# A change to a kernel

A Trainium2 kernel in Tile. Each change is traced through the code before it is run; then its result is given, and at the end why.

## The reference

~~~python
import math
import jax, jax.numpy as jnp
from jax import lax
import numpy as np
D_MODEL = 1024
BATCH = 1
SEQ = 1024
DEPTH = 2
D_BRANCH = D_MODEL
S5_GROUP = 16
S5_GROUPS = D_BRANCH // S5_GROUP
S5_STATE = 64
S5_DT_MIN = 1e-3
S5_DT_MAX = 1e-1
POOL_WINDOWS = (2, 4, 8, 16)
POOL_GROUP = D_BRANCH // len(POOL_WINDOWS)
CONV_EXPAND = 2
D_CONV = CONV_EXPAND * D_MODEL
CONV_WIDTH = 3
N_EVEN = (DEPTH + 1) // 2
N_ODD = DEPTH // 2
RMS_EPS = 1e-6
kernel_name = "hybrid_s5_pool_shortconv_trunk"
def rmsnorm(x, g):
    xf = x.astype(jnp.float32)
    return xf * lax.rsqrt(jnp.mean(xf * xf, axis=-1, keepdims=True) + RMS_EPS) * g
def _cmul(ar, ai, br, bi):
    return ar * br - ai * bi, ar * bi + ai * br
def _scan_combine(e1, e2):
    a1r, a1i, b1r, b1i = e1
    a2r, a2i, b2r, b2i = e2
    ar, ai = _cmul(a2r, a2i, a1r, a1i)
    br, bi = _cmul(a2r, a2i, b1r, b1i)
    return ar, ai, br + b2r, bi + b2i
def s5_mixer(u, a_re, a_im, log_dt, b_re, b_im, c_re, c_im, d_skip, w_glu, b_glu):
    f32 = jnp.float32
    bsz, seq, _ = u.shape
    u = u.astype(f32)
    ug = u.reshape(bsz, seq, S5_GROUPS, S5_GROUP)
    dt = jnp.exp(log_dt.astype(f32))[:, None]
    lam_re = a_re.astype(f32)
    lam_im = a_im.astype(f32)
    mag = jnp.exp(lam_re * dt)
    ang = lam_im * dt
    lb_re = mag * jnp.cos(ang)
    lb_im = mag * jnp.sin(ang)
    den = lam_re * lam_re + lam_im * lam_im
    f_re = ((lb_re - 1.0) * lam_re + lb_im * lam_im) / den
    f_im = (lb_im * lam_re - (lb_re - 1.0) * lam_im) / den
    bb_re, bb_im = _cmul(f_re[..., None], f_im[..., None],
                         b_re.astype(f32), b_im.astype(f32))
    bu_re = jnp.einsum('blgh,gph->blgp', ug, bb_re)
    bu_im = jnp.einsum('blgh,gph->blgp', ug, bb_im)
    a_r = jnp.broadcast_to(lb_re, (1, seq) + lb_re.shape)
    a_i = jnp.broadcast_to(lb_im, (1, seq) + lb_im.shape)
    _, _, s_re, s_im = lax.associative_scan(
        _scan_combine, (a_r, a_i, bu_re, bu_im), axis=1)
    y = (jnp.einsum('blgp,ghp->blgh', s_re, c_re.astype(f32))
         - jnp.einsum('blgp,ghp->blgh', s_im, c_im.astype(f32)))
    y = y.reshape(bsz, seq, D_BRANCH) + d_skip * u
    y = jax.nn.gelu(y)
    z = y @ w_glu + b_glu
    val, gate = jnp.split(z, 2, axis=-1)
    return val * jax.nn.sigmoid(gate)
def pool_mixer(u, w_pool, scale):
    bsz, seq, _ = u.shape
    uf = u.astype(jnp.float32)
    cs = jnp.cumsum(uf, axis=1)
    pos = jnp.arange(seq)
    pooled = []
    for gi, w in enumerate(POOL_WINDOWS):
        c = cs[..., gi * POOL_GROUP:(gi + 1) * POOL_GROUP]
        shifted = jnp.pad(c, ((0, 0), (w, 0), (0, 0)))[:, :seq]
        count = jnp.minimum(pos + 1, w).astype(jnp.float32)[:, None]
        pooled.append((c - shifted) / count)
    diff = jnp.concatenate(pooled, axis=-1) - uf
    diff = diff.reshape(bsz, seq, len(POOL_WINDOWS), POOL_GROUP)
    out = jnp.einsum('blgc,gcd->blgd', diff, w_pool).reshape(bsz, seq, D_BRANCH)
    return out * scale
def short_conv_mixer(h, w_in, conv_w, conv_b, w_out):
    z = h @ w_in
    x_in, b_gate, c_gate, g = jnp.split(z, 4, axis=-1)
    v = c_gate * x_in
    conv = lax.conv_general_dilated(
        v, conv_w.astype(v.dtype)[:, None, :], window_strides=(1,),
        padding=[(CONV_WIDTH - 1, 0)], dimension_numbers=('NWC', 'WIO', 'NWC'),
        feature_group_count=D_CONV) + conv_b
    y = b_gate * conv * jax.nn.silu(g)
    return y @ w_out
def setup_inputs(seed: int = 0) -> dict:
    key = jax.random.key(seed)
    ks = jax.random.split(key, 24)
    f32 = jnp.float32
    nrm = lambda k, shape, s: jax.random.normal(k, shape, f32) * s
    x = jax.random.normal(ks[0], (BATCH, SEQ, D_MODEL), f32)
    norm_g = 1.0 + nrm(ks[1], (DEPTH, D_MODEL), 0.02)
    final_g = 1.0 + nrm(ks[2], (D_MODEL,), 0.02)
    ev_w_in = nrm(ks[3], (N_EVEN, D_MODEL, 4 * D_BRANCH), D_MODEL ** -0.5)
    ev_w_out = nrm(ks[4], (N_EVEN, 2 * D_BRANCH, D_MODEL), (2 * D_BRANCH) ** -0.5)
    n_idx = jnp.arange(S5_STATE, dtype=f32)
    s5_a_re = -0.5 + nrm(ks[5], (N_EVEN, S5_GROUPS, S5_STATE), 0.01)
    s5_a_im = math.pi * n_idx + nrm(ks[6], (N_EVEN, S5_GROUPS, S5_STATE), 0.01)
    s5_log_dt = jax.random.uniform(ks[7], (N_EVEN, S5_GROUPS), f32,
                                   math.log(S5_DT_MIN), math.log(S5_DT_MAX))
    bs = (2.0 * S5_GROUP) ** -0.5
    cscale = (2.0 * S5_STATE) ** -0.5
    s5_b_re = nrm(ks[8], (N_EVEN, S5_GROUPS, S5_STATE, S5_GROUP), bs)
    s5_b_im = nrm(ks[9], (N_EVEN, S5_GROUPS, S5_STATE, S5_GROUP), bs)
    s5_c_re = nrm(ks[10], (N_EVEN, S5_GROUPS, S5_GROUP, S5_STATE), cscale)
    s5_c_im = nrm(ks[11], (N_EVEN, S5_GROUPS, S5_GROUP, S5_STATE), cscale)
    s5_d = nrm(ks[12], (N_EVEN, D_BRANCH), 1.0)
    s5_w_glu = nrm(ks[13], (N_EVEN, D_BRANCH, 2 * D_BRANCH), D_BRANCH ** -0.5)
    s5_b_glu = nrm(ks[14], (N_EVEN, 2 * D_BRANCH), 0.01)
    pool_w = nrm(ks[15], (N_EVEN, len(POOL_WINDOWS), POOL_GROUP, POOL_GROUP), POOL_GROUP ** -0.5)
    pool_scale = 1.0 + nrm(ks[16], (N_EVEN, D_BRANCH), 0.02)
    sc_w_in = nrm(ks[17], (N_ODD, D_MODEL, 4 * D_CONV), D_MODEL ** -0.5)
    sc_conv_w = nrm(ks[18], (N_ODD, CONV_WIDTH, D_CONV), CONV_WIDTH ** -0.5)
    sc_conv_b = nrm(ks[19], (N_ODD, D_CONV), 0.01)
    sc_w_out = nrm(ks[20], (N_ODD, D_CONV, D_MODEL), D_CONV ** -0.5)
    return {"x": x, "norm_g": norm_g, "final_g": final_g,
            "ev_w_in": ev_w_in, "ev_w_out": ev_w_out,
            "s5_a_re": s5_a_re, "s5_a_im": s5_a_im, "s5_log_dt": s5_log_dt,
            "s5_b_re": s5_b_re, "s5_b_im": s5_b_im, "s5_c_re": s5_c_re, "s5_c_im": s5_c_im,
            "s5_d": s5_d, "s5_w_glu": s5_w_glu, "s5_b_glu": s5_b_glu,
            "pool_w": pool_w, "pool_scale": pool_scale,
            "sc_w_in": sc_w_in, "sc_conv_w": sc_conv_w, "sc_conv_b": sc_conv_b,
            "sc_w_out": sc_w_out}
def reference(x, norm_g, final_g, ev_w_in, ev_w_out, s5_a_re, s5_a_im, s5_log_dt,
              s5_b_re, s5_b_im, s5_c_re, s5_c_im, s5_d, s5_w_glu, s5_b_glu,
              pool_w, pool_scale, sc_w_in, sc_conv_w, sc_conv_b, sc_w_out):
    out_dtype = x.dtype
    h_res = x.astype(jnp.float32)
    for layer in range(DEPTH):
        h = rmsnorm(h_res, norm_g[layer])
        if layer % 2 == 0:
            i = layer // 2
            z = h @ ev_w_in[i]
            u_a, g_a, u_b, g_b = jnp.split(z, 4, axis=-1)
            y_a = s5_mixer(u_a, s5_a_re[i], s5_a_im[i], s5_log_dt[i], s5_b_re[i], s5_b_im[i],
                           s5_c_re[i], s5_c_im[i], s5_d[i], s5_w_glu[i], s5_b_glu[i])
            y_b = pool_mixer(u_b, pool_w[i], pool_scale[i])
            y = jnp.concatenate([y_a * jax.nn.silu(g_a), y_b * jax.nn.silu(g_b)], axis=-1)
            h_res = h_res + y @ ev_w_out[i]
        else:
            i = layer // 2
            h_res = h_res + short_conv_mixer(h, sc_w_in[i], sc_conv_w[i], sc_conv_b[i], sc_w_out[i])
    return rmsnorm(h_res, final_g).astype(out_dtype)
_drawn_inputs = setup_inputs
def setup_inputs(seed=0):
    import zlib
    import numpy as np
    out = dict(_drawn_inputs(seed))
    spreads = {}
    factors = {'final_g': 21.608,
     's5_a_re': 64.0,
     's5_a_im': 41.392,
     's5_log_dt': 41.808,
     's5_b_re': 58.168,
     's5_b_im': 57.584,
     's5_c_re': 58.336,
     's5_c_im': 58.912,
     's5_b_glu': 157.475,
     'pool_scale': 53.423,
     'sc_conv_b': 25.352,
     's5_d': 2.812}
    for name, (base, spread) in spreads.items():
        noise = np.random.default_rng([zlib.crc32(name.encode()), seed]).standard_normal(out[name].shape)
        drawn = base * np.exp(spread * noise) if base else spread * noise
        out[name] = __import__('jax').numpy.asarray(drawn.astype(out[name].dtype))
    for name, factor in factors.items():
        out[name] = (out[name] * factor).astype(out[name].dtype)
    return out
~~~

## The kernel

This version passes the check below. Parts that the changes do not touch are left out, as marked.

~~~python
import math
from contextlib import ExitStack
import concourse.bass as bass
import concourse.tile as tile
from concourse import mybir
from concourse._compat import with_exitstack
F32 = mybir.dt.float32
F32R = mybir.dt.float32r
I32 = mybir.dt.int32
AF = mybir.ActivationFunctionType
ALU = mybir.AluOpType
P = 128
T = 1024
# ... lines 14 to 22 left out
def trunk(ctx: ExitStack, tc: tile.TileContext, a: dict, out: bass.AP):
# ... lines 24 to 27 left out
    wp = ctx.enter_context(tc.tile_pool(name="wp", bufs=2))
# ... lines 29 to 32 left out
    V, A, G, PE, S = nc.vector, nc.scalar, nc.gpsimd, nc.tensor, nc.sync
    LD = nc.scalar
    ctr = [0]
    def slot(tag, shape, dtype=F32):
        ctr[0] += 1
        return sp.tile(shape, dtype, tag=tag, name=f"{tag}_{ctr[0]}")
# ... lines 39 to 42 left out
    g1, g2, gf, psc, bval, bgate = (vec[:, i * 8 : i * 8 + 8] for i in range(6))
    cw = [vec[:, 48 + 16 * i : 64 + 16 * i] for i in range(3)]
    cb = vec[:, 96:112]
    def acc_tile():
        ctr[0] += 1
        return ps_acc.tile([P, T], F32, tag="acc", name=f"acc_{ctr[0]}")
# ... lines 49 to 52 left out
    def act_slot(k, shape):
        ctr[0] += 1
        return ap_.tile(shape, F32R, tag=f"a{k}", name=f"a{k}_{ctr[0]}")
# ... lines 56 to 59 left out
    def split_to(h, l, src, scale=None, e=None):
        if scale is None:
            A.activation(h, src, AF.Copy)
            (e or V).tensor_tensor(out=l, in0=src, in1=h, op=ALU.subtract)
        else:
            A.activation(h, src, AF.Copy, scale=scale)
            V.scalar_tensor_tensor(out=l, in0=src, scalar=scale, in1=h, op0=ALU.mult, op1=ALU.subtract)
# ... lines 67 to 70 left out
    def load(u):
        ctr[0] += 1
        u.raw = wp.tile([P, T], F32, tag="raw", name=f"raw_{ctr[0]}")
        LD.dma_start(u.raw[:, : u.cols], u.src)
    def wsplit(u):
        ctr[0] += 1
        u.hi = wp.tile([P, T], F32R, tag="whi", name=f"whi_{ctr[0]}")
        u.lo = wp.tile([P, T], F32R, tag="wlo", name=f"wlo_{ctr[0]}")
        c = u.cols
        split_to(u.hi[:, :c], u.lo[:, :c], u.raw[:, :c])
    def mm_k(u, acc, k, first, last, parts, wk=None):
        h, l = parts
        wk = k if wk is None else wk
        w1 = u.hi[:, wk * P : wk * P + P]
        w2 = u.lo[:, wk * P : wk * P + P]
# ... lines 86 to 104 left out
    def at(d, s, f):
        d.setdefault(s, []).append(f)
    def rms_work(sums_of, dst, n):
        nb = n // P
        def small():
            sums = sums_of()
# ... lines 111 to 133 left out
    rs = {}
# ... lines 135 to 158 left out
    LR = slot("LR", [P, 2, NG, 8])
# ... lines 160 to 177 left out
    def tt(e, o, x, y, op):
        e.tensor_tensor(out=o, in0=x, in1=y, op=op)
# ... lines 180 to 220 left out
    def s5_tables():
# ... lines 222 to 225 left out
        work = [w[:, i] for i in range(17, 21)]
# ... lines 227 to 242 left out
        A.activation(cs, ab, AF.Sin, bias=half_pi, scale=-1.0)
# ... lines 244 to 352 left out
    def s5_step(i, odd):
# ... lines 354 to 357 left out
        sh, tmp = [P, 2, 8, n], {}
# ... lines 359 to 374 left out
    def y_prep(k):
# ... lines 376 to 387 left out
        for ri in range(2):
            A.activation(Sq[64 * ri : 64 * ri + 64], s5["W"][p0, ri, g0 : g0 + 8], AF.Copy)
# ... lines 390 to 395 left out
    def y_work(k):
        def piece(q):
# ... lines 398 to 403 left out
            for i in range(4):
                g = 4 * q + i
                PE.matmul(ps[:, i * P : i * P + P], lhsT=Mi[:, 8 * (k % 2) + g], rhs=U[:, g], start=True, stop=False)
                PE.matmul(ps[:, i * P + 1 : i * P + P], lhsT=Mo[:, g], rhs=Sq[:, g, 0 : NC - 1], start=False, stop=True)
            A.activation(w, ps, AF.Square, scale=math.sqrt(0.044715))
            V.scalar_tensor_tensor(out=w, in0=w, scalar=1.0, in1=ps, op0=ALU.add, op1=ALU.mult)
            A.activation(w, w, AF.Tanh, scale=math.sqrt(2.0 / math.pi))
# ... lines 411 to 417 left out
    def evac_ua(m):
        def f(u):
            t = slot("t0", [P, T])
            tt(V, t, u.acc, rs["t"], ALU.mult)
            S.dma_start(ud[m].rearrange("p j c -> p (j c)"), t)
        return f
    def silu2(g, acc, th=None):
        th = acc if th is None else th
        tt(V, g, acc, rs["t"], ALU.mult)
        A.activation(th, g, AF.Tanh, scale=0.5)
        V.scalar_tensor_tensor(out=g, in0=th, scalar=1.0, in1=g, op0=ALU.add, op1=ALU.mult)
    def evac_ga(m):
        def f(u):
            g = slot(f"t{m % 2}", [P, T])
            silu2(g, u.acc)
            if m == 6:
                rs["sga"] = g
            else:
                S.dma_start(sgad[m], g)
# ... lines 437 to 443 left out
    def evac_ub(m):
        gi, kk = m // 2, m % 2
        def f(u):
            w = 2 << gi
            x = slot(f"t{kk}", [P, T])
            tt(V, x, u.acc, rs["t"], ALU.mult)
            cur = x
            for lv in range(gi + 1):
                o = slot(f"t{2 + lv % 2}", [P, T])
                shift_add(o, cur, 1 << lv)
                cur = o
            p = slot("t4", [P, T])
            V.scalar_tensor_tensor(out=p, in0=cur, scalar=1.0 / w, in1=x, op0=ALU.mult, op1=ALU.subtract)
            iv = invc[:, 16 * gi : 16 * gi + 16].rearrange("p (j c) -> p j c", c=2)
            pb, xb, cbk = blk(p), blk(x), blk(cur)
            tt(V, pb[:, :, 0:2], cbk[:, :, 0:2], iv, ALU.mult)
            tt(V, pb[:, :, 0:2], pb[:, :, 0:2], xb[:, :, 0:2], ALU.subtract)
            if kk == 0:
                pl["h"] = slot("td0", [P, 2, T], F32R)
                pl["l"] = slot("td1", [P, 2, T], F32R)
            split_to(pl["h"][:, kk], pl["l"][:, kk], p)
        return f
    def evac_gb(m):
        def f(u):
            g = slot(f"t{5 + m % 2}", [P, T])
            silu2(g, u.acc, slot("t7", [P, T]))
            pl["g", m % 2] = g
        return f
    def mm_pool(u, work):
        u.accs = []
        for d in range(2):
            acc = acc_tile()
# ... lines 476 to 479 left out
        def f(u):
            for d in range(2):
                m = 2 * gi + d
                y = slot("t8" if d == 0 else "t4", [P, T])
                V.scalar_tensor_tensor(out=y, in0=u.accs[d], scalar=psch[:, m : m + 1], in1=pl["g", d],
                                       op0=ALU.mult, op1=ALU.mult)
                S.dma_start(ybd[m], y)
        return f
    D_ = {}
    def fetch(name, m, tags, src):
        def f():
            t = D_[name, m] = slot(tags[m % len(tags)], [P, T])
            LD.dma_start(t, src(m))
        return f
    def evac_fb(m):
        def f(u):
            x = D_["x", m]
            tt(V, x, u.acc, x, ALU.add)
            S.dma_start(hpd[m], x)
        return f
    HB = ("LR", "C1", "B1", "B2", "C2", "t8", "K", "t7")
    H0, H1 = slice(0, 512), slice(512, T)
    PARTS = {1: ("A11", "B11"), 6: ("S2", "T2"), 7: ("S3", "T3"), 5: ("S1", "T1"),
             2: ("A12", "B21"), 4: ("A22", "T4"), 3: ("S4", "B22")}
    ORDER = (1, 6, 7, 5, 2, 4, 3)
    op_ = {}
    def op_tiles(name):
        if name in ("B11", "T2"):
            if name == "B11":
# ... lines 509 to 514 stand in the diff
            i = 2 * ("T3", "T1", "T4", "B22").index(name)
            op_[name] = (act_slot(i, [P, 4, 512]), act_slot(i + 1, [P, 4, 512]))
    def op_split(name, k, src, scale=None, e=None):
        if k == 0:
            op_tiles(name)
        h, l = op_[name]
        split_to(h[:, k], l[:, k], src, scale, e)
    wring, bring = [0], [0, [None] * 3, None]
    class Pair:
        def __init__(self, i, src, name, out, late, fetch=None):
            self.i, self.src, self.name, self.out, self.late, self.fetch = i, src, name, out, late, fetch
            self.bank, self.w, self.done = {}, {}, set()
        def load(self):
            self.raw = []
            for j in range(2):
                ctr[0] += 1
                t = slot(f"t{j}", [P, T]) if self.i % 2 else wp.tile([P, T], F32, tag="raw", name=f"raw_{ctr[0]}")
                LD.dma_start(t, self.src[j])
                self.raw.append(t)
            r0, r1 = self.raw
            self.a = {"A11": r0[:, H0], "A12": r0[:, H1], "A21": r1[:, H0], "A22": r1[:, H1]}
        def sums(self, i):
            if i not in (6, 7, 3):
                return
            a = self.a
            if i == 6:
                st = slot(f"t{2 + self.i % 2}", [P, 2, 512])
                a["S1"], a["S2"] = st[:, 0], st[:, 1]
                tt(G, a["S1"], a["A21"], a["A22"], ALU.add)
                tt(G, a["S2"], a["S1"], a["A11"], ALU.subtract)
            elif i == 7:
                a["S3"] = a["A11"]
                tt(G, a["S3"], a["A11"], a["A21"], ALU.subtract)
            else:
                a["S4"] = a["S2"]
                tt(G, a["S4"], a["A12"], a["S2"], ALU.subtract)
        def split(self, i):
            ctr[0] += 1
            t = wp.tile([P, 2, 512], F32R, tag=("whi", "wlo")[wring[0] % 2], name=f"ws_{ctr[0]}")
            wring[0] += 1
            self.w[i] = t
            split_to(t[:, 0], t[:, 1], self.a[PARTS[i][0]])
        def mm(self, i):
            r = bring[0] % 6
            if r < 3:
                bring[1][r] = acc_tile()
            j, half = bring[2][bring[0]] if bring[0] < 6 else (r % 3, r // 3)
            bank = self.bank[i] = bring[1][j][:, (H0, H1)[half]]
            bring[0] += 1
            h, l = op_[PARTS[i][1]]
            w = self.w[i]
            for k in range(4):
                w1, w2 = w[:, 0, k * P : k * P + P], w[:, 1, k * P : k * P + P]
                for j, (wt, x) in enumerate(((w1, h), (w1, l), (w2, h))):
                    PE.matmul(bank, lhsT=wt, rhs=x[:, k], start=k == 0 and j == 0, stop=k == 3 and j == 2)
        def post(self, i):
            bk = self.bank[i]
            if i == 1:
                self.o = [self.out(0), None]
                A.activation(self.o[0][:, H0], bk, AF.Copy)
            elif i == 6:
                tt(V, self.o[0][:, H1], self.o[0][:, H0], bk, ALU.add)
                if 2 in self.done:
                    self.first()
            elif i == 2:
                if 6 in self.done:
                    self.first()
            elif i == 7:
                self.o[1] = self.out(1)
                tt(V, self.o[1][:, H0], self.o[0][:, H1], bk, ALU.add)
            elif i == 5:
                tt(V, self.o[1][:, H1], self.o[1][:, H0], bk, ALU.add)
                tt(V, self.o[0][:, H1], self.o[0][:, H1], bk, ALU.add)
            elif i == 4:
                tt(V, self.o[1][:, H0], self.o[1][:, H0], bk, ALU.add)
                if self.fetch:
                    self.fetch()
            else:
                tt(V, self.o[0][:, H1], self.o[0][:, H1], bk, ALU.add)
            self.done.add(i)
# ... lines 595 to 613 stand in the diff
            if t + 2 < n:
                seq[t + 2][0].split(seq[t + 2][1])
            if t + 4 < n:
                seq[t + 4][0].sums(seq[t + 4][1])
            if t:
                q, j = seq[t - 1]
                later += q.post(j)
            for f in tail.get(t - n + 7, []):
                f()
            for f in later[:2]:
                f()
# ... lines 625 to 632 stand in the diff
        return lambda: seq[-1][0].post(seq[-1][1])
# ... lines 634 to 641 stand in the diff
            t = slot(HB[m] if j else ("t9", "t6")[m % 2], [P, T])
            if j:
                D_["ya", m] = t
            return t
        def fetch():
            D_["sga", m] = slot(f"t{4 + m % 2}", [P, T])
            LD.dma_start(D_["sga", m], sgad[m])
        def late(o):
            s, y = D_["sga", m], o[1]
            return [
                lambda: A.activation(o[0], o[0], AF.Tanh, bias=bgh[:, m : m + 1], scale=0.5),
                lambda: V.scalar_tensor_tensor(out=s, in0=o[0], scalar=1.0, in1=s, op0=ALU.add, op1=ALU.mult),
                lambda: V.scalar_tensor_tensor(out=y, in0=y, scalar=bval[:, m : m + 1], in1=s,
                                               op0=ALU.add, op1=ALU.mult),
            ]
        return Pair(m, (glu[8 + m], glu[m]), ("glu", m), out, late, fetch)
    ss2 = {}
    def evac_fa(m):
        def f(u):
            x = D_["hp", m]
            h = D_["h", m] = slot(HB[m], [P, T])
            tt(V, h, u.acc, x, ALU.add)
            S.dma_start(hrd[m], h)
            if m == 0:
                ss2["a"] = slot("t6", [P, T])
                A.activation(ss2["a"], h, AF.Square)
            else:
                q = slot(f"t{4 + m % 2}", [P, T])
                A.activation(q, h, AF.Square)
                tt(G, ss2["a"], ss2["a"], q, ALU.add)
        return f
    def fa_half(m, hs):
        u, x = units[idx["fa", m]], D_["hp", m]
        if hs is H0:
            D_["h", m] = slot(HB[m], [P, T])
            if m == 6:
                ss2["q"] = slot("t9", [P, 2, 512])
        h, q = D_["h", m], ss2["q"][:, m % 2]
        tt(V, h[:, hs], u.acc[:, hs], x[:, hs], ALU.add)
        A.activation(q, h[:, hs], AF.Square)
        if hs is H1:
            S.dma_start(hrd[m], h)
    def ss_half(m, hs):
        tt(V, ss2["a"][:, hs], ss2["a"][:, hs], ss2["q"][:, m % 2], ALU.add)
    def mm_halves(hs):
        def f(u, work):
            places = spread(work, 15)
            us = [units[idx["fa", m]] for m in (6, 7)]
            for i, u in enumerate(us):
                if hs is H0:
                    u.acc = acc_tile()
                for k in range(NK):
                    if i or k:
                        for g in next(places):
                            g()
                    h, l = act[k]
                    w1, w2 = u.hi[:, k * P : k * P + P], u.lo[:, k * P : k * P + P]
                    for j, (w, x) in enumerate(((w1, h), (w1, l), (w2, h))):
                        PE.matmul(u.acc[:, hs], lhsT=w, rhs=x[:, hs], start=k == 0 and j == 0, stop=k == NK - 1 and j == 2)
        return f
    H_ = {}
    def x_pair(i):
        def late(v):
            H_["t"] = [None, None]
            c = H_["c"]
            def start(j):
                t = H_["t"][j] = slot(HB[2 + j], [P, T])
                n = 2 * i + j
                A.activation(t, v[j], AF.Identity, bias=cb[:, n : n + 1], scale=cw[2][:, n : n + 1])
            def tap(j, s):
                n = 2 * i + j
                t, w = H_["t"][j], cw[2 - s][:, n : n + 1]
                tb, vb = blk(t), blk(v[j])
                V.scalar_tensor_tensor(out=t[:, s * P :], in0=v[j][:, : T - s * P], scalar=w, in1=t[:, s * P :],
                                       op0=ALU.mult, op1=ALU.add)
                V.scalar_tensor_tensor(out=tb[:, 0:s, 1:], in0=vb[:, 8 - s :, 0 : P - 1], scalar=w, in1=tb[:, 0:s, 1:],
                                       op0=ALU.mult, op1=ALU.add)
            return [lambda: tt(G, v[1], v[1], c[1], ALU.mult), lambda: tt(V, v[0], v[0], c[0], ALU.mult),
                    lambda: start(0), lambda: tap(0, 1), lambda: tap(0, 2),
                    lambda: start(1), lambda: tap(1, 1), lambda: tap(1, 2)]
        return late
    def g_pair(i):
        def late(g):
            def one(j):
                th = slot(f"t{4 + j}", [P, T])
                A.activation(th, g[j], AF.Tanh, scale=0.5)
                V.scalar_tensor_tensor(out=g[j], in0=th, scalar=1.0, in1=g[j], op0=ALU.add, op1=ALU.mult)
                tt(G, H_["t"][j], H_["t"][j], g[j], ALU.mult)
            return [lambda: one(0), lambda: None, lambda: one(1)]
        return late
    def b_pair(i):
        def late(b):
            def one(j):
                tt(V, b[j], b[j], H_["t"][j], ALU.mult)
                S.dma_start(y2d[2 * i + j], b[j])
            return [lambda: one(0), lambda: one(1)]
        return late
    SC = (("c", 32, lambda i: lambda o: [], ("t9", HB[0])), ("x", 0, x_pair, ("t6", HB[1])),
          ("g", 48, g_pair, (HB[4], HB[5])), ("b", 16, b_pair, (HB[6], HB[7])))
    def sc_pair(i, j):
        key, base, kind, tags = SC[j]
        def out(r):
            if r == 0:
                H_[key] = [None, None]
            t = H_[key][r] = slot(tags[r], [P, T])
            return t
        return Pair(4 * i + j, (scin[base + 2 * i], scin[base + 2 * i + 1]), (key, i), out, kind(i))
    J_ = {"T": {}, "o": {}, "w": {}, "raw": {}, "h": {}, "bank": {}, "ring": 0, "acc": [None] * 3}
    JT = (1, 5, 7, 6, 4, 2, 3)
    JO = {0: (HB[0], HB[1]), 1: (HB[4], HB[5]), 2: (HB[2], HB[3]), 3: (HB[6], HB[7])}
    def y2_load(o, n0, n, hs):
        S.dma_start(o, y2d[n0 : n0 + n, :, hs].rearrange("n p t -> p n t"))
    def x_load(k, hs):
        if "x" not in J_:
            J_["x"] = slot("big", [P, 8, T])
        y2_load(J_["x"][:, 2 * k : 2 * k + 2, hs], 2 * k, 2, hs)
    def b21_load(k):
        y2_load(J_["x"][:, 2 * k : 2 * k + 2, H1], 8 + 2 * k, 2, H0)
# ... lines 760 to 777 left out
        A.activation(t, t, AF.Copy, scale=-1.0)
    def plus(t, src):
        G.dma_start(t, src, accum_op=ALU.add)
# ... lines 781 to 801 left out
            t = wp.tile([P, T], F32, tag="raw", name=f"raw_{ctr[0]}")
# ... lines 803 to 817 left out
            h = wp.tile([P, T], F32R, tag="whi", name=f"whi_{ctr[0]}")
            l = wp.tile([P, T], F32R, tag="wlo", name=f"wlo_{ctr[0]}")
# ... lines 820 to 827 left out
    def j_mm(t, mid):
# ... lines 829 to 832 left out
        bank = J_["bank", t] = J_["acc"][r % 3][:, (H0, H1)[r // 3]][:, : c.stop - c.start]
        J_["ring"] += 1
        wh, wl = J_["w", min(t, 24 + t % 4)]
        for n in range(8):
# ... lines 837 to 839 left out
            w1, w2 = wh[:, n * P : n * P + P], wl[:, n * P : n * P + P]
# ... lines 841 to 867 left out
        A.activation(o, o, AF.Copy, scale=gf[:, 2 * p + 1 : 2 * p + 2])
# ... lines 869 to 878 left out
    def j_rms(c, last):
        def sums():
            if "rs" not in J_:
                J_["rs"] = slot("rs", [P, T])
            return [J_["ss"][:, c]] + ([J_["sq"]] if last else [])
# ... lines 884 to 893 left out
    win, wout, glu, scin, scout, pw = a["win"], a["wout"], a["glu"], a["scin"], a["scout"], a["pw"]
# ... lines 895 to 911 left out
    for m in range(8):
        add(("fb", m), Unit(wout[8 + m], mm_full, evac_fb(m),
                            fetch=fetch("x", m, ("t9", "rs", "t0"), lambda m: a["xT"][m])))
    glu_pairs = [glu_pair(m) for m in range(8)]
    for m in range(8):
        half = {6: H0, 7: H1}.get(m)
        add(("fa", m), Unit(wout[m], mm_halves(half) if half else mm_full, None if half else evac_fa(m),
                            fetch=fetch("hp", m, ("t2", "t3"), lambda m: hpd[m]) if m < 7 else None))
    sc_pairs = [sc_pair(i, j) for i in range(8) for j in range(4)]
    s5["U"] = {}
    odd_work, even_work = [], []
    def w_alloc():
        s5["W"] = slot("big", [P, 2, 32, NC])
        odd_work.extend(s5_step(i, True) for i in range(4))
        even_work.extend(s5_step(i, False) for i in range(4))
    def at_mid(s, work):
        mids.setdefault(s, []).extend(work)
# ... lines 929 to 932 left out
    for k in range(8):
# ... lines 934 to 937 left out
        if k % 2 == 0:
            o = [lambda k=k, i=i: odd_work[k // 2 - 1][i]() for i in range(4)] if k else [lambda: None] * 4
            at_mid(s, [t[0], x[0], t[1], x[1], *n, o[0], t[2], *b])
        else:
            at_mid(s, [t[0], o[1], x[0], t[1], o[2], x[1], *n, t[2], o[3], *b])
    at_mid(9, x_work(7))
    at_mid(10, [lambda i=i: odd_work[3][i]() for i in range(4)])
    for i, m in enumerate((("gb", 6), ("gb", 7), ("ga", 2), ("ga", 3))):
        at_mid(idx[m], [lambda i=i, j=j: even_work[i][j]() for j in range(4)])
# ... lines 947 to 949 left out
    def c2_load():
        s5["C2"] = slot("C2", [P, NG, NH])
        S.dma_start(s5["C2"], a["cswap"])
        ts(G, s5["C2"], s5["C2"], -1.0, ALU.mult)
    ysteps = [idx["ga", 3] + i for i in range(4)] + [idx["fb", 1] + i for i in range(4)]
    at(pre, 11, c2_load)
    for k in range(8):
# ... lines 957 to 959 left out
        at_mid(ysteps[k], y_work(k))
        if k != 3:
            at(pre, ysteps[k] + 1, lambda k=k: y_store(k))
    def yb_load(k):
        h, l = act_tiles(k)
        D_["yb", k] = l.bitcast(F32)
        S.dma_start(D_["yb", k], ybd[k])
    def yb_split(k):
        split_to(*act[k], D_["yb", k])
    def y_load(ks):
        for k in ks:
            D_["y", k] = slot(HB[k], [P, T])
            S.dma_start(D_["y", k], yd[k].rearrange("p j c -> p (j c)"))
    def tmps():
        D_["tmp"] = [slot(f"t{4 + i}", [P, 2, 512]) for i in range(2)]
    def tmp(k):
        return D_["tmp"][k // 2][:, k % 2]
    def y_ops(k):
        y0, y1 = D_["y", k], D_["y", k + 4]
        return [
            lambda: (op_split("B11", k, y0[:, H0], 0.5), tt(G, tmp(k), y1[:, H1], y0[:, H1], ALU.subtract)),
            lambda: (op_split("B21", k, y1[:, H0], 0.5), tt(V, y0[:, H0], y0[:, H0], tmp(k), ALU.add)),
            lambda: (op_split("T2", k, y0[:, H0], 0.5), tt(G, y0[:, H1], y1[:, H1], y0[:, H0], ALU.subtract)),
            lambda: tt(G, y1[:, H0], y1[:, H0], y0[:, H0], ALU.subtract),
        ]
    def next_ya(ks):
        for k in ks:
            h, l = act_tiles(k)
            split_to(h, l, D_["ya", k], 0.25)
    g7 = idx["fb", 0] - 1
    at_mid(g7, [lambda k=k: (yb_load(k), yb_split(k - 3) if k > 2 else None) for k in range(7)])
    at(post, g7, lambda: (yb_load(7), mi_load(2), S.dma_start(sgad[6], rs["sga"]), y_store(3), [yb_split(k) for k in range(4, 8)]))
# ... lines 992 to 994 left out
    at(pre, f7 - 2, tmps)
    for k in range(4):
        at_mid(f7 - 2 + k // 2, [lambda k=k, i=i: y_ops(k)[i]() for i in range(4)])
    at(pre, f7, lambda: (glu_pairs[0].load(), glu_pairs[1].load()))
    at(post, f7, lambda: begin_pairs(glu_pairs, "glu"))
    glu_work = {0: [lambda: units[f7].evac(units[f7])]}
    for k in range(4):
        at(glu_work, k // 2, lambda k=k: op_split("T3", k, tmp(k), 0.5))
        at(glu_work, 2 + k // 2, lambda k=k: op_split("T1", k, D_["y", k][:, H1], 0.5))
        at(glu_work, 4 + k // 2, lambda k=k: op_split("T4", k, D_["y", k + 4][:, H0], 0.5))
        at(glu_work, 7 + k // 2, lambda k=k: op_split("B22", k, D_["y", k + 4][:, H1], 0.5))
    fa0 = idx["fa", 0]
    def first_of(s):
        load(units[s])
        load(units[s + 1])
    glu_tail = {1: [lambda: first_of(fa0)], 4: [lambda: next_ya((0, 1))], 5: [lambda: wsplit(units[fa0]), lambda: next_ya((2, 3))]}
    f6, f7a = idx["fa", 6], idx["fa", 7]
    def h_part(k, hs, gain=True, e=V):
        h, r = D_["h", k][:, hs], rs["t"][:, hs]
        if gain:
# ... lines 1015 to 1024 stand in the diff
                h_part(k, H0)
# ... lines 1026 to 1077 stand in the diff
               4: [lambda: [jb_split(1, n) for n in range(4)], lambda: jw_load(5)],
               5: [lambda: jw_split(0), lambda: [jb_split(1, n) for n in range(4, 8)], lambda: jw_load(3),
                   lambda: jw_load(6), lambda: jw_load(7), lambda: jw_sum(4)]}
    j_pre, j_mid = {}, {}
    NS = 32
    for w in range(1, 28):
        at(j_pre, {26: 18, 27: 20}.get(w, w - 1), lambda w=w: jw_split(w))
    for x in range(6):
        i = JT[x + 1]
        for n in range(8):
            if x == 0:
                at(j_pre, n // 2, lambda i=i, n=n: jb_sum(i, n, V))
            at(j_pre, 4 * x + n // 2, lambda i=i, n=n: jb_split(i, n))
    for x in (1, 2):
        for n in range(8):
            at(j_pre, 4 * x + n // 2 - 1, lambda i=JT[x + 1], n=n: jb_sum(i, n, V))
    for k in range(4):
# ... lines 1095 to 1098 left out
    for p in range(4):
# ... lines 1100 to 1109 left out
        at(j_pre, 22 + p, lambda p=p: j_sq(p, H0))
    rH, rQ = j_rms(H0, False), [j_rms(at_q(q), True) for q in range(2)]
    j_mid[26] = {4: [rH[0]]}
    j_mid[27] = {7: [rH[1]]}
    for m in range(8):
        at(j_pre, 28 + m // 2, lambda m=m: j_norm(m, H0, G if m % 2 else V))
# ... lines 1116 to 1120 left out
    def norm_q(q):
        c = at_q(q)
        j_norm(6, c, V, True)
        for m, e in ((7, G), (0, V), (1, V), (2, G), (3, V), (4, V), (5, G)):
            j_norm(m, c, e)
    at(j_pre, 31, lambda: norm_q(0))
    xs = slot("big", [P, NK, T])
    for i in range(3):
        ctr[0] += 1
        u = units[i]
        if i < 2:
            u.raw = wp.tile([P, T], F32, tag="raw", name=f"raw_{ctr[0]}")
            u.hi = wp.tile([P, T], F32R, tag="whi", name=f"whi_{ctr[0]}")
            u.lo = wp.tile([P, T], F32R, tag="wlo", name=f"wlo_{ctr[0]}")
        else:
            u.raw, u.hi, u.lo = slot("t0", [P, T]), slot("t1", [P, T], F32R), slot("td1", [P, T], F32R)
    def x_in(k, n0=0, n1=T):
        S.dma_start(xs[:, k, n0:n1], a["xT"][k, :, n0:n1])
    def w_in(i, c0, c1):
        S.dma_start(units[i].raw[:, c0:c1], win[i, :, c0:c1])
    def x_split(k, n0=0, n1=T):
        h, l = act_tiles(k) if n0 == 0 else act[k]
        g = g1[:, k : k + 1]
        A.activation(h[:, n0:n1], xs[:, k, n0:n1], AF.Copy, scale=g)
        V.scalar_tensor_tensor(out=l[:, n0:n1], in0=xs[:, k, n0:n1], scalar=g, in1=h[:, n0:n1],
                               op0=ALU.mult, op1=ALU.subtract)
    def w_split(i, c0, c1):
        u = units[i]
        split_to(u.hi[:, c0:c1], u.lo[:, c0:c1], u.raw[:, c0:c1])
    ssq = slot("t8", [P, T])
    def sq_x(k):
        if k == 0:
            A.activation(ssq, xs[:, k], AF.Square)
        else:
            q = slot(f"t{6 + k % 2}", [P, T])
            A.activation(q, xs[:, k], AF.Square)
            tt(V, ssq, ssq, q, ALU.add)
    warm = cp.tile([P, 1], F32, name="warm")
    A.activation(warm, ones[:, 0:1], AF.Tanh)
    wps = aux_tile()
    for i in range(14):
        PE.matmul(wps[:, 0:P], lhsT=ones, rhs=ones, start=True, stop=True)
# ... lines 1163 to 1193 left out
    for i in range(3, 5):
        load(units[i])
    ts(V, psch, psc, 0.5, ALU.mult)
    ts(V, bgh, bgate, 0.5, ALU.mult)
    for i in range(3):
        units[i].acc = acc_tile()
    rs["t"] = slot("rs", [P, T])
    s5_tables()
    rw = rms_work(lambda: [ssq], lambda: rs["t"], T)
    order = [(k, i) for k in range(6) for i in range(3)] + [(k, i) for i in range(3) for k in (6, 7)]
    for k, i in order:
        if (k, i) == (6, 0):
            rw[0]()
        elif (k, i) == (6, 1):
            wsplit(units[3])
        elif (k, i) == (7, 1):
            rw[1]()
            A.activation(warm, ones[:, 0:1], AF.Tanh)
        mm_k(units[i], units[i].acc, k, k == 0, k == NK - 1, act[k])
    def steps(s0, s1, first, early=False):
        for s in range(s0, s1):
            u = units[s]
            if s == s0 and early:
                first()
            if s + 1 < s1:
                wsplit(units[s + 1])
            if s + 2 < s1:
                load(units[s + 2])
            if u.fetch:
                u.fetch()
            if s == s0:
                if not early:
                    first()
            elif units[s - 1].evac:
                units[s - 1].evac(units[s - 1])
            for f in pre.get(s, []):
                f()
            u.mm(u, mids.get(s, []))
            for f in post.get(s, []):
# ... lines 1233 to 1239 stand in the diff
        for k in range(5, 8):
            for f in late[:3] if k == 7 else []:
# ... lines 1242 to 1248 stand in the diff
            j_post(t - 1)
        else:
            late = end2()
        for f in j_pre.get(t, []):
            f()
        if t in (1, 2):
            late[t - 1]()
        j_mm(t, j_mid.get(t, {}))
    j_post(NS - 1)
    for f in j_pre[NS] + rQ[1]:
        f()
    norm_q(1)
def kernel(**inputs):
    import numpy as np
    import concourse.bacc as bacc
    from concourse.bass_utils import run_bass_kernel_spmd
    x = {k: np.asarray(v) for k, v in inputs.items()}
# ... lines 1266 to 1294 left out
    arrays = {
# ... lines 1296 to 1306 left out
        "glu": units_of(x["s5_w_glu"][0]),
# ... lines 1308 to 1313 left out
    aps = {k: nc.dram_tensor(f"in_{k}", v.shape, mybir.dt.from_np(v.dtype), kind="ExternalInput").ap()
           for k, v in arrays.items()}
    out = nc.dram_tensor("out_t", (NK, P, T), F32, kind="ExternalOutput").ap()
# ... lines 1317 to 1321 left out
~~~

## The check

Each version is built for the chip and then run in the instruction-level simulator with its race detector on. The run must end, and the outputs must be finite and agree with the reference within bounds. A version can fail by a data race, a semaphore race, a deadlock, NaN or inf, wrong values, a read of memory that it has not written, or a refusal by the build. The simulator fills memory that was never written with NaN and refuses most reads of bytes that still belong to an earlier tile. Tile gives a tile its slot at its first write; tiles of one tag take their slots in the order in which the code first writes them, while other ready work may be reordered; a deadlock over slots is found when the kernel is built.

## Change 1, to the kernel above

~~~diff
--- before.py
+++ after.py
@@ -509,6 +509,8 @@
                 op_["big"] = slot("big", [P, 4, 4, 512], F32R)
             i = 0 if name == "B11" else 2
             op_[name] = (op_["big"][:, i], op_["big"][:, i + 1])
+        elif name == "B12":
+            op_[name] = (op_["big"][:, 2], op_["big"][:, 3])
         elif name == "B21":
             op_[name] = tuple(slot(f"td{i}", [P, 4, 512], F32R) for i in range(2))
         else:
@@ -595,19 +597,21 @@
             return self.late(self.o) if i == 3 else []
         def first(self):
             tt(V, self.o[0][:, H0], self.o[0][:, H0], self.bank[2], ALU.add)
-    START = {"glu": (1, 6, 2, 7, 5, 4, 3), "sc": (1, 2, 6, 7, 5, 4, 3)}
-    BANKS = {"glu": ((0, 0), (1, 0), (2, 0), (0, 1), (1, 1), (2, 1)), "sc": ((0, 0), (1, 0), (2, 0), (2, 1), (0, 1), (1, 1))}
+    START = {"glu": (1, 6, 2, 7, 5, 4, 3)}
+    BANKS = {"glu": ((0, 0), (1, 0), (2, 0), (0, 1), (1, 1), (2, 1)), "sc": ((0, 0), (1, 0), (2, 0), (0, 1), (1, 1), (2, 1))}
     def sequence(pairs, kind):
+        if kind == "sc":
+            return [(p, i) for p in pairs for i in ORDER]
         st = [(pairs[j], i) for i in START[kind][:5] for j in range(2)]
         st += [(pairs[j], i) for j, i in ((0, 4), (0, 3), (1, 4), (1, 3))]
         return st + [(p, i) for p in pairs[2:] for i in ORDER]
-    def run_pairs(pairs, kind, work, pework, tail):
+    def run_pairs(pairs, kind, work, tail, later=()):
         seq = sequence(pairs, kind)
         bring[2] = BANKS[kind]
         n = len(seq)
-        later = []
+        later = list(later)
         bring[0] = 0
-        loads = {seq.index((p, 3)) - 1: pairs[p.i + 2] for p in pairs[:-2]}
+        loads = {seq.index((p, 3)) - 1: q for p, q in zip(pairs, pairs[2:])}
         for t, (p, i) in enumerate(seq):
             for f in work.get(t, []):
                 f()
@@ -625,8 +629,6 @@
             later = later[2:]
             if t in loads:
                 loads[t].load()
-            for f in pework.get(t, []):
-                f()
             p.mm(i)
         for f in later:
             f()
@@ -634,8 +636,9 @@
     def begin_pairs(pairs, kind):
         seq = sequence(pairs, kind)
         for p, i in seq[:2]:
+            p.sums(i)
             p.split(i)
-        for p, i in seq[:4]:
+        for p, i in seq[2:4]:
             p.sums(i)
     def glu_pair(m):
         def out(j):
@@ -1015,10 +1018,6 @@
             V.scalar_tensor_tensor(out=h, in0=h, scalar=g2[:, k : k + 1], in1=r, op0=ALU.mult, op1=ALU.mult)
         else:
             tt(e, h, h, r, ALU.mult)
-    def h_gain():
-        for k in range(6):
-            h = D_["h", k][:, H1]
-            A.activation(h, h, AF.Copy, scale=g2[:, k : k + 1])
     def h_b11():
         for k in range(5):
             if k < 4:
@@ -1026,52 +1025,92 @@
             if k:
                 op_split("B11", k - 1, D_["h", k - 1][:, H0])
     def h_b21(k):
-        op_split("B21", k, D_["h", k + 4][:, H0], e=V if k % 2 else G)
-    def h_diff(k):
-        x, y = D_["h", k + 4][:, H1], D_["h", k][:, H1]
-        if k < 2:
-            tt(G, tmp(k), x, y, ALU.subtract)
-        else:
-            V.scalar_tensor_tensor(out=tmp(k), in0=x, scalar=g2[:, k + 4 : k + 5], in1=y, op0=ALU.mult, op1=ALU.subtract)
-    def h_t2():
-        for k in range(4):
-            tt(G if k % 2 else V, tmp(k), tmp(k), rs["t"][:, H1], ALU.mult)
-        b = [D_["h", k][:, H0] for k in range(4)]
-        for k in range(5):
-            if k < 4:
-                tt(V, b[k], b[k], tmp(k), ALU.add)
-            if k:
-                op_split("T2", k - 1, b[k - 1])
+        h_part(k + 4, H0)
+        op_split("B21", k, D_["h", k + 4][:, H0])
+    def h_b12(k):
+        h_part(k, H1)
+        op_split("B12", k, D_["h", k][:, H1])
+    def h_b22(k):
+        h_part(k + 4, H1)
+        op_split("B22", k, D_["h", k + 4][:, H1])
+        tt(G, tmp(k), D_["h", k + 4][:, H1], D_["h", k][:, H1], ALU.subtract)
     def h_t1(k):
-        h_part(k + 4, H1, k > 1, G)
-        tt(G, D_["h", k][:, H1], D_["h", k + 4][:, H1], D_["h", k][:, H0], ALU.subtract)
+        h = D_["h", k]
+        tt(V, h[:, H1], h[:, H1], h[:, H0], ALU.subtract)
+        op_split("T1", k, h[:, H1])
+        tt(V, h[:, H0], D_["h", k + 4][:, H1], h[:, H1], ALU.subtract)
+        tt(G, D_["h", k + 4][:, H0], D_["h", k + 4][:, H0], h[:, H0], ALU.subtract)
+    def h_t2(k):
+        op_split("T2", k, D_["h", k][:, H0])
     def h_t4(k):
-        tt(G, D_["h", k + 4][:, H0], D_["h", k + 4][:, H0], D_["h", k][:, H0], ALU.subtract)
+        op_split("T4", k, D_["h", k + 4][:, H0])
     def rs_new():
         rs["t"] = slot("rs", [P, T])
     rms2 = [rms_work(lambda hs=hs: [ss2["a"][:, hs]], lambda hs=hs: rs["t"][:, hs], 512) for hs in (H0, H1)]
     def placed(n, d):
         return [lambda i=i: [f() for f in d.get(i, [])] for i in range(n)]
     at(pre, f6, fetch("hp", 7, ("t2", "t3"), lambda m: hpd[m]))
-    at_mid(f6, placed(15, {3: [lambda: (sc_pairs[0].load(), sc_pairs[1].load())], 6: [h_gain],
-                           9: [lambda: fa_half(6, H0), lambda: ss_half(6, H0)]}))
+    at_mid(f6, placed(15, {3: [lambda: (sc_pairs[0].load(), sc_pairs[1].load())], 9: [lambda: fa_half(6, H0), lambda: ss_half(6, H0)]}))
     at(pre, f7a, lambda: (rs_new(), fa_half(7, H0), ss_half(7, H0)))
-    at_mid(f7a, placed(15, {3: [rms2[0][0], tmps, lambda: h_diff(0), lambda: h_diff(1)],
+    at_mid(f7a, placed(15, {3: [rms2[0][0]],
                             7: [rms2[0][1]], 8: [lambda: fa_half(6, H1), h_b11],
-                            9: [lambda: ss_half(6, H1), lambda: begin_pairs(sc_pairs, "sc")]}))
-    sc_work = {0: [lambda: fa_half(7, H1), lambda: h_part(4, H0), lambda: ss_half(7, H1), lambda: h_part(5, H0)],
-               1: [lambda: h_b21(0), lambda: h_part(6, H0), lambda: h_b21(1), lambda: h_part(7, H0),
-                   lambda: h_diff(2), lambda: h_b21(2), lambda: h_b21(3)],
-               3: [lambda: h_diff(3)],
-               4: [h_t2]}
-    for k in range(4):
-        at(sc_work, 5, lambda k=k: op_split("T3", k, tmp(k)))
-        at(sc_work, 6, lambda k=k: h_t1(k))
-        at(sc_work, 7, lambda k=k: op_split("T1", k, D_["h", k][:, H1]))
-        at(sc_work, 7, lambda k=k: h_t4(k))
-        at(sc_work, 8, lambda k=k: op_split("T4", k, D_["h", k + 4][:, H0]))
-        at(sc_work, 9, lambda k=k: op_split("B22", k, D_["h", k + 4][:, H1]))
-    sc_pe = {1: [rms2[1][0]], 3: [rms2[1][1]]}
+                            9: [lambda: ss_half(6, H1), lambda: (first_w(0, 0), first_w(1, 0))]}))
+    fw, fo, facc = {}, {}, {}
+    def first_w(u, kh):
+        ctr[0] += 1
+        if u < 2:
+            t = fw[u, kh] = wp.tile([P, 2, 512], F32R, tag=("whi", "wlo")[u], name=f"ws_{ctr[0]}")
+        else:
+            if u == 2:
+                fw["x", kh] = act_slot(kh, [P, 2, 2, 512])
+            t = fw[u, kh] = fw["x", kh][:, u - 2]
+        split_to(t[:, 0], t[:, 1], sc_pairs[u // 2].raw[u % 2][:, (H0, H1)[kh]])
+    def first_mm(n):
+        q, u = n // 4, n % 4
+        half, kh = q // 2, q % 2
+        if kh == 0 and u % 2 == 0:
+            facc[half, u // 2] = acc_tile()
+        bank = facc[half, u // 2][:, (H0, H1)[u % 2]]
+        h, l = op_[("B11", "B21", "B12", "B22")[q]]
+        w = fw[u, kh]
+        for k in range(4):
+            w1, w2 = w[:, 0, k * P : k * P + P], w[:, 1, k * P : k * P + P]
+            for j, (wt, x) in enumerate(((w1, h), (w1, l), (w2, h))):
+                PE.matmul(bank, lhsT=wt, rhs=x[:, k], start=kh == 0 and k == 0 and j == 0, stop=kh == 1 and k == 3 and j == 2)
+    def first_out(half, u):
+        if half == 0:
+            t = fo[u] = slot(("t9", "t3", "t6", HB[1])[u], [P, T])
+            H_.setdefault("cx"[u // 2], [None, None])[u % 2] = t
+        hs = (H0, H1)[half]
+        A.activation(fo[u][:, hs], facc[half, u // 2][:, (H0, H1)[u % 2]], AF.Copy)
+    first_pre = {0: [lambda: fa_half(7, H1), lambda: first_w(2, 0), lambda: ss_half(7, H1)],
+                 1: [lambda: first_w(3, 0), lambda: h_b21(0)],
+                 2: [lambda: first_w(0, 1), lambda: h_b21(1)],
+                 3: [lambda: first_w(1, 1), lambda: h_b21(2)],
+                 4: [lambda: h_b21(3), lambda: first_w(2, 1)],
+                 5: [lambda: first_w(3, 1), lambda: first_out(0, 0), lambda: h_b12(0)],
+                 6: [lambda: first_out(0, 1), lambda: h_b12(1), lambda: h_b12(2), tmps],
+                 7: [lambda: first_out(0, 2), lambda: h_b12(3)],
+                 8: [lambda: h_b22(0), lambda: h_b22(1)],
+                 9: [lambda: h_b22(2), lambda: h_b22(3)],
+                 10: [lambda: h_t1(0)],
+                 11: [lambda: h_t1(1)],
+                 12: [lambda: h_t2(0), lambda: h_t2(1), lambda: first_out(0, 3), lambda: h_t1(2)],
+                 13: [lambda: first_out(1, 0), lambda: h_t1(3)],
+                 14: [lambda: first_out(1, 1), lambda: h_t2(2), lambda: h_t2(3), lambda: h_t4(0)],
+                 15: [lambda: first_out(1, 2), lambda: h_t4(1), lambda: h_t4(2), lambda: h_t4(3)]}
+    first_pe = {2: [rms2[1][0]], 4: [rms2[1][1]]}
+    at(first_pre, 4, lambda: sc_pairs[2].load())
+    at(first_pre, 6, lambda: sc_pairs[3].load())
+    at(first_pre, 14, lambda: begin_pairs(sc_pairs[2:], "sc"))
+    sc_work = {0: [lambda: first_out(1, 3), lambda: [op_split("T3", k, tmp(k)) for k in range(4)]]}
+    def first_pairs():
+        for n in range(16):
+            for f in first_pre.get(n, []):
+                f()
+            for f in first_pe.get(n, []):
+                f()
+            first_mm(n)
     sc_tail = {-2: [lambda: jw_load(0), lambda: jw_load(1)],
                2: [lambda: [x_load(k, H0) for k in range(4)], lambda: jw_load(4)],
                3: [lambda: jw_load(2), lambda: [x_load(k, H1) for k in range(4)]],
@@ -1233,7 +1272,7 @@
                 f()
     N = len(units)
     steps(3, fa0, lambda: [units[i].evac(units[i]) for i in range(3)], True)
-    end = run_pairs(glu_pairs, "glu", glu_work, {}, glu_tail)
+    end = run_pairs(glu_pairs, "glu", glu_work, glu_tail)
     next_ya((4,))
     def first_fa():
         late = end()
@@ -1242,7 +1281,8 @@
                 f()
             next_ya((k,))
     steps(fa0, N, first_fa, True)
-    end2 = run_pairs(sc_pairs, "sc", sc_work, sc_pe, sc_tail)
+    first_pairs()
+    end2 = run_pairs(sc_pairs[2:], "sc", sc_work, sc_tail, sc_pairs[1].late([fo[2], fo[3]]))
     late = []
     for t in range(NS):
         if t:
~~~

### Trace

1. Hunks in order.
 - `op_tiles`: "B12" becomes views 2,3 of `op_["big"]`.
 - `sequence`/`BANKS`/`run_pairs`: "sc" is now plain `ORDER`; `pework` goes, an initial `later` comes, and `loads` uses `zip(pairs, pairs[2:])`.
 - `begin_pairs`: `sums` before `split` for the first two entries.
 - `h_*`: gain and norm now go through `h_part`; T1, T2 and T4 are rebuilt in place in `D_["h",k]`.
 - `f6`/`f7a` mids: `h_gain`, `h_diff` and `tmps` leave; two `first_w` arrive.
 - `first_w/first_mm/first_out/first_pairs`: pairs 0 and 1 as plain products. Tags touched include whi, wlo, a0, a1, acc, t9, t3, t6, HB[1], t4, t5, t2.
 - Call sites: `first_pairs()`, then `sc_pairs[2:]` (30 pairs, 210 products).

2. Is the plain product algebraically right? For n, q=n//4 selects B11, B21, B12, B22; half=q//2, kh=q%2. Weights are `raw[u % 2][:, (H0, H1)[kh]]`: kh=0 with B11/B12 (k 0..3), kh=1 with B21/B22 (k 4..7). So half 0 = A11·B11 + A12·B21 and half 1 = A11·B12 + A12·B22, per unit. `u//2` selects the c or x pair, matching `"cx"[u // 2]`. Correct.

3. PSUM flags. `start` holds only at kh=0,k=0,j=0 and `stop` only at kh=1's last product. Bank u is half (512 fp32 = 2 KiB) of a [P,1024] tile, so each open group has a whole bank. The Trainium skill's PSUM page says a first matmul clears the bits of its whole bank and of no other, so the group left open from n=0 to n=4 is not disturbed by n=1..3. The `rms2` matmuls between them do not use `facc`; their tile lies in lines left out.

4. Accumulator slots. Three per set is what `bring[1]` holds. In order: fa6, fa7, facc[0,0] (n=0), facc[0,1] (n=2), facc[1,0] (n=8), facc[1,1] (n=10).
 - facc[0,0] takes the slot before fa6's. facc[0,1] takes fa6's, read by `fa_half(6, H1)` in f7a. facc[1,0] takes fa7's, read in `first_pre[0]`.
 - facc[1,1] takes facc[0,0]'s, read at pre 5 and 6.
 - run_pairs t=0 takes facc[0,1]'s (read at 7 and 12); t=1 takes facc[1,0]'s (13, 14).
 - t=2 takes facc[1,1]'s, read at 15 and by `first_out(1, 3)` in `sc_work[0]`.
 Every predecessor's last reader stands earlier in the code, so no slot cycle.

5. Is each product finished before its `first_out`? Half 0: units end at n=4..7, reads at 5, 6, 7, 12. Half 1: n=12..15, reads at 13, 14, 15 and sc_work[0]. All follow.

6. Weight slots. whi has two buffers, holding fa6.hi and fa7.hi. `first_w(0,0)` sits at placed index 9 of f7a, which precedes i=1,k=2; unit 6's products ended at i=0,k=7, so its slot can be released. `first_w(0,1)` at pre 2 takes fa7's, done. wlo behaves alike with u=1. fw[0,0] is last read at n=8, fw[1,0] at 9, fw[0,1] at 12, fw[1,1] at 13. `begin_pairs` at 14 splits twice; glu made 56 splits, so `wring` is even and whi then wlo follow, displacing fw[0,0] and fw[1,0]. t=0 and t=1 displace the others. Clean.

7. a0/a1: `fw["x", kh]` is [P,2,2,512] = 8 KiB, the bytes of a [P,4,512] operand of the same tag. `act[0]` is last read in f7a, before pre 0. fw["x",0] is read at n=2,3,10,11; fw["x",1] at 6,7,14,15. T3 takes a0,a1 in `sc_work[0]`, after n=15. B22 (a6,a7) comes at pre 8, T1 (a2,a3) at 10, T4 (a4,a5) at 14, all after f7a.

8. Does B12 collide with T2 in big[2:4]? B12 is read at n=8..11; `h_t2(0)` is at pre 12. The tile is the same one, so the overwrite is an ordinary tracked write after read. `op_["big"]` exists from B11 (f7a index 8). No clash.

9. Raw buffers. Pair 0 (raw) is read by first_w up to pre 3; pair 2 loads at pre 4. Pair 1 (t0,t1) is read up to pre 5; pair 3 loads at pre 6.

10. h values. Removing `h_gain` leaves h[k] H1 ungained, and `h_part` in `h_b12`/`h_b22` multiplies by g2 and r once. r for H1: `ss_half(7,H1)` at pre 0, `rms2[1]` at pe 2 and 4, first use at pre 5. r for H0 comes at f7a index 7. tmp=B22−B12=T3 at pre 8/9, before `h_t1` alters H1. `h_t1`: H1=B12−B11=T1; H0=B22−T1=T2; h[k+4] H0=B21−T2=T4. These are the sums `post` expects, with S3=A11−A21 and S4=A12−S2.

11. Output slots. t9: `ss2["q"]` last read at pre 0, fo[0] at 5. t3: hp7 last read at pre 0, fo[1] at 6. t6: `ss2["a"]` last read at pe 2, fo[2] at 7. HB[1]: h[1] last read by `h_t2(1)`, which stands just before `first_out(0, 3)` in list 12; h_t1(1) was at 11. The order inside list 12 holds.

12. t3 again: `sums(6)` of pair 3 writes slot t3. seq index 8 gives t=4. fo[1] is read by `tt(G, v[1], v[1], c[1])`, run from `later[:2]` at t=0, after `first_out(1, 3)` in that trip's work. Pair 2 uses t2, freed from hp6.

13. The x taps: start(0) writes HB[2] at t=1, start(1) HB[3] at t=2; h[2],h[3] were last read at pre 14. g outputs HB[4] (t=1) and HB[5] (t=3); h[4],h[5] were last read at 14 and 15. The eight late items drain at t=3, before g's late at t=7. `c` is captured when `late` is called, after H_["c"] is set.

14. `begin_pairs` for sc: split(1) reads A11, sums(6) makes S1,S2, split(6) uses S2, then sums(7) overwrites A11. Pair 3: at t=5 the split of index 7 precedes sums of index 9. For glu the first two entries are i=1, where sums returns at once. `post(2)` finds 6 in done, so `first()` runs. Products at 210 end a full bank set; `end2` posts the last before j_mm(0). Tail keys are relative to n, so last-pair timing is unchanged. t4/t5: T3 is split in sc_work[0], before g_pair takes them.

15. Weighing: no fault was found. The riskiest access is fo[3] taking HB[1] while h[1] is live; `12: [lambda: h_t2(0), lambda: h_t2(1), lambda: first_out(0, 3), ...]` closes it. What remains is left-out lines (`rms_work`, `j_mm` head, pool sizes). The forecast is a pass.

Verdict before the run: it passes the check (chance of passing: 86 in 100).

### Result

The version passed the check. It also gave the right result on a Trainium2 chip.

## Why change 1 passed

A near version gave wrong values:

~~~text
output 0 (1, 1024, 1024): relative error 2.220e-02 (under 2e-2 is asked for); farthest at (0, 0, 314): -30.90609359741211 for -18.53700065612793
~~~

From that version to this one:

~~~diff
--- before.py
+++ after.py
@@ -1283,5 +1283,5 @@
     steps(fa0, N, first_fa, True)
     first_pairs()
-    end2 = run_pairs(sc_pairs[2:], "sc", sc_work, sc_tail, sc_pairs[1].late(fo))
+    end2 = run_pairs(sc_pairs[2:], "sc", sc_work, sc_tail, sc_pairs[1].late([fo[2], fo[3]]))
     late = []
     for t in range(NS):
~~~

The place where the near version broke is the hand-over of pair 1's results. Pairs 0 and 1 no longer pass through `Pair.post`, so the work that `post` would queue is built at the call: `sc_pairs[1].late([fo[2], fo[3]])`.

`SC` lists "c" first and "x" second, so pair 0 is c and pair 1 is x. `first_out` fills `fo` by unit, and `"cx"[u // 2]` makes fo[0], fo[1] the c halves and fo[2], fo[3] the x halves. `x_pair`'s `late(v)` indexes only v[0] and v[1], multiplies them by `c = H_["c"]`, then runs the convolution taps. The list maps v[0] to fo[2] and v[1] to fo[3], giving c·x.

The near version passed the dictionary `fo`. There v[0] and v[1] are fo[0] and fo[1], the same tiles as c[0] and c[1], so the first product became c·c. All bytes were written and ordered, hence finite values: relative error 2.220e-02 against 2e-2. Only channels of i=0 take that product, two of sixteen units, which fits the small excess.

The deciding rule comes from the code: `late` expects its own pair's two outputs at positions 0 and 1. `later = list(later)` then seeds the queue, and `for f in later[:2]` runs the work from the first trip.

The trace in hindsight. No step in it fails. The outcome rested on the schedule, slot and algebra steps, but the place the near version breaks was hardly tested: step 13 closes only "`c` is captured when `late` is called", and step 12 has fo[1] read as c[1]. No step sets `[fo[2], fo[3]]` against `v[0]` and `v[1]`, and step 15 names HB[1] as the riskiest access instead. The result settles the doubts step 15 leaves open in left-out lines: `rms_work`, the head of `j_mm` and the pool sizes. Step 3 leaned on the unprinted tile of the `rms2` matmuls, step 4 on the unprinted depth of `ps_acc`, step 6 on the unprinted `spread` and step 7 on the unprinted `act_tiles`.

To carry over. When a change takes items out of a shared loop and calls their follow-up by hand, check that each argument's positions 0 and 1 are the tensors the callback indexes, since a wrong but written tile can give only finite wrong values.
